# A change to a kernel

A Trainium2 kernel in raw Bass. Each change is traced through the code before it is run; then its result is given, and at the end why.

## The inputs

From the reference program:

~~~python
D_MODEL = 1024
BATCH = 1
SEQ = 256
DEPTH = 2
CTX_LEN = 256
GRID_W = 64
CHUNK = 64
CONV_W = 5
EPS = 1e-6
SSD_HEAD_DIM = 64
SSD_INNER = D_MODEL
SSD_HEADS = SSD_INNER // SSD_HEAD_DIM
SSD_GROUPS = 2
SSD_STATE = 128
SSD_CONV_DIM = SSD_INNER + 2 * SSD_GROUPS * SSD_STATE
GLA_HEADS = 4
GLA_KEY = D_MODEL // 2
GLA_VAL = D_MODEL
GLA_DK = GLA_KEY // GLA_HEADS
GLA_DV = GLA_VAL // GLA_HEADS
GLA_GATE_RANK = 16
GLA_GATE_NORM = 16.0
GDN_DK = 128
GDN_DV = 128
GDN_QK_HEADS = D_MODEL // GDN_DK
GDN_V_HEADS = 2 * GDN_QK_HEADS
GDN_KEY = GDN_QK_HEADS * GDN_DK
GDN_VAL = GDN_V_HEADS * GDN_DV
GDN_CONV_DIM = 2 * GDN_KEY + GDN_VAL
D_FF = ((8 * D_MODEL + 3 * 256 - 1) // (3 * 256)) * 256
EV_SPLITS = (SSD_INNER, SSD_CONV_DIM, SSD_HEADS, SSD_HEADS,
             GLA_KEY, GLA_KEY, GLA_VAL, GLA_VAL, GLA_GATE_RANK, GLA_GATE_RANK)
EV_IN = sum(EV_SPLITS)
EV_OUT = SSD_INNER + GLA_VAL
OD_IN = sum(OD_SPLITS)
OD_OUT = GDN_VAL
~~~

The reference program's inputs, by name, type and shape:

~~~text
x: float32 [1, 256, 1024]
c: float32 [1, 1024]
ctx: float32 [1, 256, 1024]
c_ctx: float32 [1024]
mod_w: float32 [2, 1024, 6144]
mod_b: float32 [2, 6144]
norm_mix: float32 [2, 1024]
norm_ffn: float32 [2, 1024]
ffn_w1: float32 [2, 1024, 2816]
ffn_w3: float32 [2, 1024, 2816]
ffn_w2: float32 [2, 2816, 1024]
ev_w_in: float32 [1, 1024, 5696]
ssd_conv_w: float32 [1, 5, 1536]
ssd_conv_b: float32 [1, 1536]
ssd_dt_bias: float32 [1, 2, 16]
ssd_a_log: float32 [1, 2, 16]
ssd_d: float32 [1, 16]
ssd_norm: float32 [1, 1024]
gla_gate_w: float32 [1, 2, 16, 512]
gla_gate_b: float32 [1, 2, 512]
gla_norm: float32 [1, 256]
ev_w_out: float32 [1, 2048, 1024]
od_w_in: float32 [1, 1024, 6208]
gdn_conv_w: float32 [1, 5, 4096]
gdn_dt_bias: float32 [1, 2, 16]
gdn_a_log: float32 [1, 2, 16]
gdn_norm: float32 [1, 128]
od_w_out: float32 [1, 2048, 1024]
final_norm: float32 [1024]
~~~

## The kernel

This version passes the check below. Parts that the changes do not touch are left out, as marked.

~~~python
from contextlib import ExitStack
import numpy as np
import concourse.bass as bass
from concourse import mybir
P = 128
F32 = mybir.dt.float32
ALU = mybir.AluOpType
ACT = mybir.ActivationFunctionType
AX_X = mybir.AxisListType.X
D = 1024
KC = D // P
CTX = 256
LAT = 256
T = CTX + LAT
# ... lines 15 to 20 left out
D_FF = ((8 * D + 3 * 256 - 1) // (3 * 256)) * 256
FC = D_FF // P
# ... lines 23 to 35 left out
CB = 256
RING = 3
# ... lines 38 to 45 left out
    at = 0
# ... lines 47 to 71 left out
def constants():
# ... lines 73 to 81 left out
    for b in range(LEV):
        same = (t >> b) == (x >> b)
        high = ((x >> b) & 1) == 1
        out[:, CI["lvl0"] + b] = same & np.where(high, t <= x, t > x)
        out[:, CI["lvl1"] + b] = same & np.where(high, t < x, t >= x)
# ... lines 87 to 111 left out
    return out
MOD_FIRST = 4
LATE = 12 - MOD_FIRST
FIRST = 2 * MOD_FIRST
MOD1_EARLY = 4
MOD1_SLOTS = (1, 2, 3, 4, 5, 6, 6, 7, 7, 8, 9, 10, 11, 12, 13, 14)
LATE_AT = {("xbc", 0): (0,), ("xbc", 1): (1,), ("xbc", 2): (2,), ("xbc", 3): (3,), ("xbc", 4): (4,), ("xbc", 5): (5,),
# ... lines 119 to 130 stand in the diff
        self.stages = {}
        self.n_out = 0
        self.n_used = 0
        self.n_rows = 0
        self.n_z = 0
        self.seven = {}
        self.down = {}
    def block(self, stage, cols, kc, outs_end, group_of=None):
# ... lines 139 to 141 left out
        elif outs_end in ("up", "down"):
            release = (outs_end, group_of)
        elif outs_end is None:
            self.n_rows += 1
            release = ("rows", self.n_rows)
        elif outs_end:
# ... lines 148 to 154 left out
    def stage(self, name, pieces):
        groups = []
        for parts, outs in pieces:
            first = self.n_out
            ids = [self.block(name, cols, kc, outs if i == len(parts) - 1 else 0)
                   for i, (cols, kc) in enumerate(parts)]
            groups.append((ids, first))
        self.stages[name] = groups
def make_plan():
    p = Plan()
    def sevens(name):
        for j in range(*SEVENS[name]):
            p.seven[name, j] = p.block(name, CB, KC, "up", (name, j))
    def downs(name):
        pairs = DOWN_PAIRS[name]
        p.down[name] = [p.block(name, CB, 2 * pairs[k % len(pairs)], "down", (name, k)) for k in range(len(pairs) * (D // CB))]
    def layer_tail(i):
        downs(f"out{i}")
        p.stage(f"ff{i}", [([(CB, KC)], 2)] * PLAIN[i])
        sevens(f"up{i}")
        downs(f"dn{i}")
    def with_late(name, n):
        groups = []
        for g in range(n):
            p.stage(name, [([(CB, KC)], 2)])
            groups += p.stages[name]
            for half in LATE_AT.get((name, g), ()):
                p.late.append(p.block("late", 2 * CB, KC // 2, None if half % 2 else 0))
# ... lines 183 to 185 left out
    with_late("xbc", XBC_T // 2)
    p.stage("small0", [([(64, KC)], 2)])
    p.late.append(p.block("late", 2 * CB, KC // 2, 0))
    with_late("qk0", 4)
    p.stage("z0", [([(CB, KC)], "z")] * 4)
    with_late("v0", 4)
    with_late("r0", 4)
# ... lines 193 to 200 stand in the diff
def pack_weights(w):
    slots = []
    def put(mat, r0, kc, c0, cols):
        a = np.zeros((P, KC * CB), mat.dtype)
        part = mat[r0:r0 + kc * P, c0:c0 + cols].reshape(kc, P, cols).transpose(1, 0, 2)
        a[:, :kc * cols] = part.reshape(P, kc * cols)
        slots.append(a)
# ... lines 208 to 224 left out
    def tail(i, w_out):
        wide(w_out, 0, D // CB, (KC, KC))
        for j in range(FC):
# ... lines 228 to 275 left out
def backbone(nc, x_in, w_in, cols_in, rows_in, gate_in, const_in, out):
    plan = make_plan()
    ctx = ExitStack()
    with ctx:
        def sb(name, shape):
            name += "_sb"
            return ctx.enter_context(nc.sbuf_tensor(name, shape, F32))
        def sem(name):
            return ctx.enter_context(nc.semaphore(name))
        xT = sb("xT", [P, KC, T])
        hT = sb("hT", [P, KC, T])
        ring = sb("ring", [P, RING, KC * CB])
# ... lines 288 to 298 left out
        ws = sb("ws", [P, 9216])
        arena = sb("arena", [P, 20480])
        extra = sb("extra", [P, 3072])
# ... lines 302 to 308 left out
        def area(where, start, *dims):
            n = int(np.prod(dims))
            a = where[:, start:start + n]
            assert start + n <= where.shape[1], (start, dims)
            names = "abcd"[:len(dims)]
            if len(dims) == 1:
                return a
            kw = {names[i]: dims[i] for i in range(len(dims) - 1)}
            return a.rearrange(f"p ({' '.join(names)}) -> p {' '.join(names)}", **kw)
# ... lines 318 to 328 left out
        raw = area(ws, 0, 2, 2, CTX + 2 * PAD)
        conv = area(ws, 1040, 2, T)
        conv_out = area(ws, 2064, 2, T)
        mod_row = area(arena, 0, MOD_FIRST * 512)
        first_home = area(arena, 4096, FIRST, KC * CB)
        late_row = wide[:, 0, :]
        hidden = area(arena, 0, FC, T)
        gate_act = ws[:, 0:T]
        mixT = area(arena, 0, 16, T)
        sides = area(arena, FC * T, 4, 4, CTX)
        first_copy, second_copy, fourth_copy, gate_near, gate_far, up_near, up_far = (ws[:, 512 + CTX * n:512 + CTX * (n + 1)] for n in range(7))
        weight_sums = area(ws, 2304, 2, 4, 4 * P)
        hidden_sums = [area(where, at, HALF_FC, CTX) for where, at in ((extra, 0), (arena, FC * T + 4 * KC // 2 * CTX), (ws, 6400))]
        UP_COPIES = (first_copy, second_copy, fourth_copy)
        UP_SUMS = [weight_sums[:, n] for n in range(2)]
        p1_copy, u2_sum, u3_sum, u4_sum = (ws[:, 512 + CTX * n:512 + CTX * (n + 1)] for n in range(4))
        down_out = [ws[:, at:at + T] for at in (0, 1536)]
        OUT_SUMS = [[area(arena, at, 4, 4 * P) for at in ats] for ats in ((16384, 8192), (4096, 6144))]
        OUT_SIDES = [[[area(arena, at, 4, CTX) for at in ats] for ats in two]
                     for two in (((18432, 19456, 10240), (12288, 13312, 14336)), ((8192, 9216, 10240), (11264, 12288, 13312)))]
        z0 = area(arena, 0, TT, D)
        x0 = area(arena, 8192, TT, D)
        y0 = area(arena, 12288, TT, D)
        bT = area(arena, 16384, SSD_G, T)
        cT = area(arena, 17408, SSD_G, T)
        b_tok = area(arena, 18432, TT, SSD_G * P)
        g_mask = area(ws, 0, 2, SSD_G, TT, P)
        g_decay = area(ws, 2048, 2, 4, P)
        e_seg = area(ws, 3072, 2, 4, P)
        p_seg = area(ws, 4096, 2, 4, P)
        g_dt = area(ws, 5120, 2, 4, P)
        xw = [area(w, at, SSD_H, SSD_P) for w, at in ((ws, 6144), (extra, 1024))]
        ytmp = area(ws, 7168, 512)
        st0 = area(ws, 8192, SSD_G, 512)
        KEYS_AFTER = 2048
        q0 = area(arena, 4096, TT, GLA_H, P)
        k0 = area(arena, 4096 + KEYS_AFTER, TT, GLA_H, P)
        v0 = area(arena, 8192, TT, D)
        r0 = area(arena, 12288, TT, D)
        gk = area(arena, 16384, TT, 2, 512)
        o0 = hT[:, :, :].rearrange("p a b -> p (a b)").rearrange("p (a b) -> p a b", a=TT)
        qk = [area(ws, 2048 * i, 8, 2, P) for i in range(3)]
        att0 = area(ws, 6144, 2, 2, P)
        kdec0 = area(ws, 6656, 3, 2 * P)
        st_gla = area(ws, 7424, 2, 2, GLA_DV)
        mod_piece = area(extra, 2048, 512)
        mod1_home = hT[:, :, :].rearrange("p a b -> p (a b)").rearrange("p (a b) -> p a b", a=2)
        k_tok0 = area(extra, 0, TT, 512)
# ... lines 377 to 381 left out
        gtmp = area(ws, 0, 1024)
        gate = extra[0:2 * RANK + 1, 2048:3072]
        q1 = const[:, CI["lvl0"]:CI["lvl0"] + 16, :].rearrange("p a b -> p (a b)").rearrange("p (h t) -> p h t", h=QK_H)
        k1 = area(arena, 0, QK_H, T)
        k_tok1 = area(arena, 4096, TT, D)
        v1 = area(arena, 8192, TT, 2 * D)
        z1 = area(arena, 16384, 2, 2 * D)
        o1 = hT[:, :, :].rearrange("p a b -> p (a b)").rearrange("p (a b) -> p a b", a=2)
        mixT1 = area(arena, 0, 16, LAT)
# ... lines 391 to 396 left out
        g_state = area(ws, 0, 2, V_H, P)
        g_inv = (area(ws, 4096, 32, 64), area(ws, 6144, 32, 64))
        g_r = (area(ws, 8192, 4, P), area(extra, 2560, 4, P))
        g_vn = area(ws, 8704, 4, P)
# ... lines 401 to 406 left out
        homes = ((ws[:, 0:2048], ws[:, 2048:4096], ws[:, 6144:8192]),
                 (extra[:, 0:2048], ws[:, 2048:4096], ws[:, 0:2048]),
                 (ring[:, 0, :], ring[:, 1, :], ring[:, 2, :]),
                 (extra[:, 0:2048], ring[:, 1, :], ring[:, 2, :]))
# ... lines 411 to 420 left out
        rs_k = arena[:, 16384:20480]
        rs_q = ws[:, 4096:6144]
# ... lines 423 to 473 left out
        OFF_SECOND = {13: 2, 21: 3}
        OFF_TAKEN = {0: 1, 14: 2, 22: 3}
        def chunk(c):
            s, cc = c // 4, c % 4
            ty, ab = cc // 2, (0, 1, 1, 0)[cc]
            return ty, ab, 2 * s + ab, ty * 4 + 2 * s + ab
# ... lines 480 to 491 stand in the diff
        def unit_weights(stage, j):
            n = plan.seven[stage, j]
            return n, ring[:, (n - FIRST) % RING, :].rearrange("p (k c m n) -> p k c m n", k=2, c=4, m=2)
        def unit_sums(stage, j):
            return SEVEN_HOMES[stage][1][unit_no(stage, j) % 2]
        def unit_bank(stage, j):
            return SEVEN_BANKS[stage][0][unit_no(stage, j) % 2]
# ... lines 499 to 502 left out
        def down_block(stage, k):
            n, part = plan.down[stage][k], down_part(stage, k)[1]
            pairs = DOWN_PAIRS[stage][part]
            a = ring[:, (n - FIRST) % RING, 0:2 * pairs * CB].rearrange("p (k c m n) -> p k c m n", k=2, c=pairs, m=2)
            return n, pairs, sum(DOWN_PAIRS[stage][:part]), a
        def down_sums(stage, k):
            if stage.startswith("out"):
                return OUT_SUMS[int(stage[3:])][k % 2]
            return weight_sums[:, (unit_no(f"up{stage[2:]}", FC - 1) + 1 + k) % 2]
        def down_products(stage, k, bank=4):
            return 4 * (DOWN_AT[stage] + k) + bank
        def down_banks(g):
            return ((0, 1, 2, (3, 0)), (4, 6, 7, (3, CTX)))[g % 2]
        def down_tokens(stage, q):
            if stage.startswith("dn"):
                return hidden[:, q, int(stage[2:]) * CTX:T], hidden[:, HALF_FC + q, int(stage[2:]) * CTX:T]
            mixed_ = mixT if stage == "out0" else mixT1
            c = q // 4 * KC + q % 4
            return mixed_[:, c, :], mixed_[:, c + 4, :]
        def down_side(stage, n, q):
# ... lines 523 to 525 left out
            return half_width(OUT_SIDES[i][q // 4][n][:, q % 4, :], i)
        def group_no(stage):
            return list(DOWN_PAIRS).index(stage) * (D // CB)
        def done_at(stage, g, tiles=0):
# ... lines 530 to 557 left out
        s_w = [sem(f"weights_ready{i}") for i in range(RING)]
        s_first = [sem(f"first_weights_ready{i}") for i in range(FIRST)]
# ... lines 560 to 566 left out
        S = {n: sem(n) for n in """
            ab_ln ab_raw beta c_ready decay dt_ln dt_raw edge edge_sums eps_set final_ready gk
            gk_ln gk_raw gl_ready gla_att gla_exp gla_far gla_kdec gla_lv gla_masked gla_near gla_out
            gla_qk gla_scores gla_taken gla_zeroed h_ready hidden k_tok k_tok1 k_tr k_tr1 l2_ln l2_mul l2_rs
            l2_sq l2_sum merged gated_last mix_rs mix_transposed mixed banks_zeroed mod_columns mod_copied mod_rows mod_taken mod1_used rows_copied rows_spread rs scaled
# ... lines 572 to 574 left out
        conv_sems = {stage: {n: sem(f"{n}_{stage}") for n in "conv padded silu tr tr_taken".split()}
                     for stage in ("xbc", "qkv")}
# ... lines 577 to 579 left out
        G = {n: sem(f"gdn_{n}") for n in """
            dec seg exp kk mul mask r_init r_out z z_copied off inv diag
            ks r v_added x vs_taken vn_taken sd s s_scaled q q_scaled q_taken o o_taken
            """.split()}
        def up_counts():
            made, copied, added = [], [], []
            for stage, (first, end) in SEVENS.items():
# ... lines 587 to 589 left out
                for j in range(first, end):
# ... lines 591 to 593 left out
                    made += [("p1", stage, j + 1)] if j + 1 < end else []
                    made += [("p3", stage, j), ("p4", stage, j)]
                    copied += [("u2", stage, j), ("u4", stage, j)]
                    copied += [("near", stage, j)] if gated else []
                    copied += [("p1", stage, j + 1)] if j + 1 < end else []
# ... lines 599 to 602 left out
            return [{name: n + 1 for n, name in enumerate(names)} for names in (made, copied, added)]
        U = {n: sem(f"up_{n}") for n in "products copies adds sums sides".split()}
        W = {n: sem(f"down_{n}") for n in "products sums paired copied added".split()}
        PRODUCT, COPY, ADD = up_counts()
        block = ctx.enter_context(nc.Block())
# ... lines 608 to 614 left out
            def link(ins):
                own(ins.then_inc(steps, 1), steps)
            return link, own
        def out_of(stage, g, f=0):
            return plan.stages[stage][g][1] + f
        CONVS = {"xbc": dict(tiles=XBC_T, n_tr=10, q_tiles=0, w="conv_w0"),
                 "qkv": dict(tiles=32, n_tr=32, q_tiles=8, w="conv_w1")}
# ... lines 622 to 635 left out
        NORM_AT = {"mix0": (0, 0), "ffn0": (1, 16), "mix1": (2, 32), "ffn1": (3, 48), "fin": (4, 56)}
        DOWN_OF = {"ffn0": "out0", "mix1": "dn0", "ffn1": "out1", "fin": "dn1"}
        MIX_AT = {"ssd": (0, 0, 1), "gla": (8, 8, 2), "gdn": (16, 12, 1)}
        NORMS = {"mix0": (0, 0, 0), "ffn0": (0, 1, 0), "mix1": (1, 0, 0), "ffn1": (1, 1, 1), "fin": (None, None, 1)}
        @block.sync
        def _(sp):
            consts = const_in.rearrange("p (a b) -> p a b", b=P)
            out1 = plan.down["out1"][0]
# ... lines 644 to 647 left out
            for n, (ncol, kc, release) in enumerate(plan.blocks):
                if n == plan.stages["ff0"][0][0][0]:
                    sp.wait_ge(S["gla_taken"], 16)
# ... lines 651 to 667 left out
                if n >= FIRST + RING:
# ... lines 669 to 671 left out
                    else:
                        sp.wait_ge({"done": s_done, "used": s_used, "rows": S["late_rows"], "z": S["z_done"], "up": U["products"], "down": W["products"]}[kind],
                               PRODUCT[("p4", *value)] if kind == "up" else down_products(*value) if kind == "down" else value)
                sp.dma_start(ring[:, (n - FIRST) % RING, 0:kc * ncol], w_in[n, :, 0:kc * ncol]).then_inc(s_w[(n - FIRST) % RING], 16)
# ... lines 676 to 679 left out
        def _(pe):
# ... lines 681 to 684 left out
            def block_ready(n):
                pe.wait_ge(s_w[(n - FIRST) % RING], 16 * ((n - FIRST) // RING + 1))
# ... lines 687 to 689 left out
            def chunk_ready(tag, c):
                n = 2 - NORMS[tag][2]
                pe.wait_ge(S["h_ready"], NORM_AT[tag][1] + (c + 1) * n)
            def late_half(n):
                if n % 2 == 0 and n not in (0, 10):
                    late_columns(n // 2 - 1)
                block = plan.late[n]
# ... lines 697 to 852 left out
            def norm_total(tag):
                lo = NORMS[tag][2] * CTX
                pe.wait_ge(S["square_used"], NORM_AT[tag][0] * KC + KC - 3)
                mm(psum[:, 5, lo:T], ones, wide[:, 2, lo:T], start=True, stop=False).then_inc(S["square_used"], 1)
                for c in (KC - 2, KC - 1):
                    pe.wait_ge(S["square"], NORM_AT[tag][0] * KC + c + 1)
                    mm(psum[:, 5, lo:T], ones, wide[:, c % 2, lo:T], start=False, stop=(c == KC - 1)).then_inc(S["square_used"], 1)
            def norm_sum(tag, c):
                lo = NORMS[tag][2] * CTX
                pe.wait_ge(S["square"], NORM_AT[tag][0] * KC + c + 1)
                mm(psum[:, 5, lo:T], ones, wide[:, c % 2, lo:T], start=(c == 0), stop=(c == KC - 1)).then_inc(S["square_used"], 1)
            def conv_stage(stage):
                C = conv_sems[stage]
                info = CONVS[stage]
                first, end = SEVENS.get(stage, (info["tiles"] // 2,) * 2)
# ... lines 868 to 882 left out
                if first < end:
# ... lines 884 to 887 left out
                    pe.wait_ge(U["copies"], COPY["far", stage, end - 1])
                    pe.wait_ge(U["adds"], ADD["up_near", stage, end - 1])
# ... lines 890 to 964 left out
            def z0_part(n):
                fill, sub = n // 4, n % 4
                g, f, bank = fill // 2, fill % 2, 2 + fill % 2
                block = plan.stages["z0"][g][0][0]
# ... lines 969 to 1032 left out
            def transpose_mix(tag, src, n_tiles, toks, first=0):
                for t in range(first, n_tiles):
                    pe.wait_ge(S["merged"], MIX_AT[tag][1] + t // MIX_AT[tag][2] + 1)
                    if MIX_AT[tag][0] + t - 1 > 0:
                        pe.wait_ge(S["mixed"], MIX_AT[tag][0] + t - 1)
# ... lines 1038 to 1041 left out
            def transpose_heads(pairs):
                for p in pairs:
                    pe.wait_ge(S["merged"], MIX_AT["gdn"][1] + 2 * p + 2)
                    pe.wait_ge(S["gated_last"], p // 2 + 1)
                    pe.wait_ge(S["mixed"], MIX_AT["gdn"][0] + p - 1)
# ... lines 1047 to 1063 left out
            def gla():
# ... lines 1065 to 1071 left out
                def near_levels(p, hh):
# ... lines 1073 to 1082 left out
                    last.then_inc(S["gla_lv"], 1)
                def tile_levels(p):
# ... lines 1085 to 1092 left out
                    last.then_inc(S["gla_lv"], 1)
# ... lines 1094 to 1116 left out
                def outputs(p):
# ... lines 1118 to 1121 left out
                    if p > 0:
                        pe.wait_ge(S["gla_taken"], p)
# ... lines 1124 to 1169 left out
            def downs(stage, tag, meanwhile=None):
# ... lines 1171 to 1174 left out
                for k in range(parts * (D // CB)):
                    block, pairs, at, a = down_block(stage, k)
                    sums = down_sums(stage, k)
# ... lines 1178 to 1180 left out
                    if g == 0 and stage.startswith("dn"):
                        pe.wait_ge(W["paired"], PAIRED_AT[stage] + at + pairs)
                    if part == 0 and g > 1:
                        pe.wait_ge(W["added"], done_at(stage, g - 1))
# ... lines 1185 to 1196 left out
                    if g == 0 and stage.startswith("out"):
                        def side_ready(n):
                            if part == 0:
                                pe.wait_ge(U["sides"], SIDES_AT[stage] + n)
                            else:
                                pe.wait_ge(W["paired"], PAIRED_AT[stage] + 4)
                        product(b0, 0, True, raw_weights(0, 0), lambda q: tokens(q, 0, 0))
                        product(b3, b3_at // CTX, True, raw_weights(1, 0), lambda q: tokens(q, 1, 0))
                        pe.wait_ge(W["sums"], DOWN_AT[stage] + k + 1)
# ... lines 1206 to 1209 left out
                        product(b0, 1, False, summed(2), side(1)).then_inc(W["products"], 1)
                        side_ready(3)
                        product(b1, 0, False, summed(3), lambda q: tokens(q, 0, 1)).then_inc(W["products"], 1)
                        side_ready(4)
                        product(b2, 1, False, raw_weights(1, 1), side(2)).then_inc(W["products"], 2)
                    else:
                        product(b0, 0, True, raw_weights(0, 0), lambda q: tokens(q, 0, 0))
                        pe.wait_ge(W["sums"], DOWN_AT[stage] + k + 1)
                        product(b0, 1, False, summed(2), side(1)).then_inc(W["products"], 1)
                        product(b1, 0, True, summed(3), lambda q: tokens(q, 0, 1))
                        product(b1, 1, False, summed(1), side(0)).then_inc(W["products"], 1)
                        product(b2, 0, True, summed(4), lambda q: tokens(q, 1, 1))
                        product(b2, 1, False, raw_weights(1, 1), side(2)).then_inc(W["products"], 1)
                        if part == 0 and g > 0:
                            pe.wait_ge(W["added"], done_at(stage, g))
                        product(b3, b3_at // CTX, True, raw_weights(1, 0), lambda q: tokens(q, 1, 0)).then_inc(W["products"], 1)
# ... lines 1226 to 1230 left out
            def sevens(stage, after=None):
                first, end = SEVENS[stage]
# ... lines 1233 to 1251 left out
                def p1(j):
# ... lines 1253 to 1255 left out
                    product(common(j), raw_weights(j, 0, 0), raw_tokens(0, 0)).then_inc(U["products"], 1)
                def p2(j):
                    if j > first:
                        pe.wait_ge(U["adds"], ADD["near", stage, j - 1])
                    product(near_bank, raw_weights(j, 0, 1), raw_tokens(1, 0)).then_inc(U["products"], 1)
                def p6(j):
                    if j == first:
                        pe.wait_ge(U["sides"], SIDES_AT[stage] + 1)
                    pe.wait_ge(U["sums"], unit_no(stage, j) + 1)
                    pe.wait_ge(U["copies"], COPY["p1", stage, j])
                    product(common(j), summed(j, 2), side(1), start=False).then_inc(U["products"], 1)
                def p7(j):
                    if j > first:
                        pe.wait_ge(U["adds"], ADD["up_near", stage, j - 1])
                    product(far_bank, summed(j, 3), side(2)).then_inc(U["products"], 1)
                def p5(j):
                    pe.wait_ge(U["copies"], COPY["u2", stage, j])
                    product(common(j), summed(j, 1), side(0), start=False).then_inc(U["products"], 1)
                def p3(j):
                    pe.wait_ge(U["copies"], COPY["u4", stage, j])
                    product(common(j), summed(j, 4), raw_tokens(1, 1), start=False).then_inc(U["products"], 1)
                def p4(j):
                    pe.wait_ge(U["adds"], ADD["up_far", stage, j])
                    product(far_bank, raw_weights(j, 1, 1), side(3), start=False).then_inc(U["products"], 1)
# ... lines 1280 to 1300 left out
            def gdn():
                def item(b, nl):
# ... lines 1303 to 1307 left out
                    if n == 0:
                        pe.wait_ge(S["l2_ln"], 16)
                        pe.wait_ge(S["l2_mul"], 8)
                        pe.wait_ge(conv_sems["qkv"]["tr_taken"], 16)
# ... lines 1312 to 1429 left out
                def state_steps(i):
# ... lines 1431 to 1440 left out
                    last.then_inc(G["sd"], 1)
# ... lines 1442 to 1526 left out
            pe.wait_ge(S["mixed"], 8)
# ... lines 1528 to 1532 left out
            def gla_transposes():
                transpose_mix("gla", o0, 8, TT)
                pe.wait_ge(S["mixed"], 16)
            pe.wait_ge(S["gla_taken"], 16)
# ... lines 1537 to 1541 left out
            def gdn_transposes():
                transpose_heads(range(5, 8))
                pe.wait_ge(S["mixed"], 24)
            transpose_heads(range(5))
            pe.wait_ge(S["mixed"], 20)
# ... lines 1547 to 1549 left out
        def _(act):
# ... lines 1551 to 1570 left out
            def norm(tag):
# ... lines 1572 to 1580 left out
                for c in range(KC):
                    tile_no = c
                    if tag in DOWN_OF:
# ... lines 1584 to 1586 left out
                        act.wait_ge(W["added"], done_at(DOWN_OF[tag], 0, c + 1))
# ... lines 1588 to 1601 left out
                for c in range(KC):
                    for s in range(s_lo, 2):
                        h = hT[:, c, seg(s)]
                        act.wait_ge(S["scaled"], h_before + c * (2 - s_lo) + s - s_lo + 1)
                        own(f(h, h, ACT.Identity, bias=mod[:, i, 24 * which + c, s:s + 1]).then_inc(S["h_ready"], 1), S["h_ready"])
                if tag != "mix1":
                    load_tables(SILU)
            def conv_stage(stage):
# ... lines 1610 to 1627 left out
                first, end = SEVENS.get(stage, (n_tiles // 2,) * 2)
# ... lines 1629 to 1637 left out
                for t in range(2 * first):
# ... lines 1639 to 1643 left out
                    s0, s1 = segs(stage, t)[0], segs(stage, t)[-1] + 1
                    act.wait_ge(s_done, b + 1)
                    f(raw[:, t % 2, s0:s1, PAD:PAD + CTX], psum[:, b % 4, s0 * CTX:T].rearrange("p (s t) -> p s t", t=CTX), ACT.Copy).then_inc(s_drained[b % 4], 1)
# ... lines 1647 to 1652 left out
                for g in range(first, end):
# ... lines 1654 to 1661 left out
                    act.wait_ge(U["products"], PRODUCT["p3", stage, g])
# ... lines 1663 to 1712 left out
            def mixed(tag, n_tiles, at, scale, dest, width):
                for t in range(n_tiles):
                    act.wait_ge(S["mix_transposed"], MIX_AT[tag][0] + t + 1)
                    own(f(dest[:, at + t, :], psum[:, 6 + t % 2, 0:width], ACT.Copy, scale=scale(t)).then_inc(S["mixed"], 1), S["mixed"])
# ... lines 1717 to 1725 left out
            def gla():
# ... lines 1727 to 1740 left out
                def square_sums(p):
                    act.wait_ge(S["gla_taken"], p + 1)
# ... lines 1743 to 1746 left out
                def level_exp(p, i):
                    u = LEVEL_UNITS * p + i
                    k = pair_at(p)[1]
                    act.wait_ge(S["gla_lv"], 3 * p + i // 2 + 1)
# ... lines 1751 to 1801 left out
            def ffn(i):
                lo = i * CTX
                for t in range(PLAIN[i]):
                    b = out_of(f"ff{i}", t, 0)
                    if t > 0:
                        act.wait_ge(S["hidden"], i * FC + t)
# ... lines 1808 to 1812 left out
                for j in range(PLAIN[i], FC):
# ... lines 1814 to 1819 left out
                    act.wait_ge(U["products"], PRODUCT["p3", stage, j])
# ... lines 1821 to 1824 left out
            def first_copied(stage, j):
                act.wait_ge(U["products"], PRODUCT["p1", stage, j])
# ... lines 1827 to 1829 left out
            def second_copied(stage, j):
                act.wait_ge(U["products"], PRODUCT["p6", stage, j])
# ... lines 1832 to 1834 left out
            def fourth_copied(stage, j):
                act.wait_ge(U["products"], PRODUCT["p5", stage, j])
                copied(stage, j, SEVEN_HOMES[stage][2][2])
            def down_copies(stage, g):
                width = slice(0, (2 - int(stage[-1])) * P)
                k = (g + 1) * len(DOWN_PAIRS[stage]) - 1
                act.wait_ge(W["products"], down_products(stage, k, 1))
                if g > 0:
                    act.wait_ge(W["added"], done_at(stage, g))
                own(f(p1_copy[:, width], psum[:, down_banks(g)[0], width], ACT.Copy).then_inc(W["copied"], 1), W["copied"])
# ... lines 1845 to 1867 left out
            def gdn():
# ... lines 1869 to 1913 left out
                def take(i):
# ... lines 1915 to 1921 left out
                    if c >= 4:
                        if i == 31:
                            act.wait_ge(G["sd"], 28)
# ... lines 1925 to 1958 left out
                def head_scales(first, end):
                    link(f(stat[:, first:end], stat[:, first:end], ACT.Ln, scale=1.0 / GDN_DV, bias=eps_col[:, 0:1]))
                    own(f(stat[:, first:end], stat[:, first:end], ACT.Exp, scale=-0.5).then_inc(S["mix_rs"], 1), S["mix_rs"])
# ... lines 1962 to 2041 left out
            norm("mix1")
            gdn_inputs()
            conv_stage("qkv")
            gdn()
            for p in range(8):
                act.wait_ge(S["mix_transposed"], MIX_AT["gdn"][0] + p + 1)
                own(f(mixT1[:, 2 * p:2 * p + 2, :].rearrange("p a b -> p (a b)"), psum[:, 6 + p % 2, :], ACT.Copy,
                      scale=cl("gdn_norm")).then_inc(S["mixed"], 1), S["mixed"])
# ... lines 2050 to 2052 left out
        @block.vector
        def _(dve):
            link, own = in_order(dve, steps["dve"])
            V = nc.vector
            def tt(o, a, b, op):
                return V.tensor_tensor(o, a, b, op)
            def stt(o, a, sc, b, op0, op1):
                return V.scalar_tensor_tensor(out=o, in0=a, scalar=sc, in1=b, op0=op0, op1=op1)
            def ts(o, a, s1, s2, op0, op1=None):
                return V.tensor_scalar(o, a, s1, s2, op0, op1) if op1 else V.tensor_scalar(o, a, s1, None, op0)
# ... lines 2063 to 2090 left out
            def norm(tag):
                i, which, s_lo = NORMS[tag]
                dve.wait_ge(S["rs"], NORM_AT[tag][0] + 1)
                for c in range(KC):
                    for s in range(s_lo, 2):
                        x, r, h = xT[:, c, seg(s)], wide[:, 2, seg(s)], hT[:, c, seg(s)]
# ... lines 2097 to 2099 left out
                        if tag == "mix1" and s == 1:
# ... lines 2101 to 2108 left out
            def l2_taken(p):
                for i in (2 * p, 2 * p + 1):
                    dve.wait_ge(S["l2_sum"], i + 1)
                    own(copy(l2_rs(i), psum[:, 4 + i % 2, l2_span(i)]).then_inc(S["l2_ln"], 1), S["l2_ln"])
            def conv_stage(stage):
# ... lines 2114 to 2126 left out
                own(V.memset(ws[:, 0:1040], 0.0).then_inc(C["padded"], 1), C["padded"])
                first, end = SEVENS.get(stage, (info["tiles"] // 2,) * 2)
                def taps(t):
                    if t - 1 > 0:
                        dve.wait_ge(C["silu"], t - 1)
                    s0, s1 = segs(stage, t)[0], segs(stage, t)[-1] + 1
                    o = conv[:, t % 2, s0 * CTX:T].rearrange("p (s t) -> p s t", t=CTX)
                    for k in range(TAPS):
                        a = raw[:, t % 2, s0:s1, k:k + CTX]
# ... lines 2136 to 2138 left out
                        elif k == 0:
# ... lines 2140 to 2146 left out
                def besides(t):
                    if stage == "qkv" and t in (28, 30):
# ... lines 2149 to 2151 left out
                    if stage == "qkv" and t == 29:
                        l2_scaled(KEYS_SCALED[t])
                    if stage == "qkv" and t == 6:
                        dve.wait_ge(S["edge"], 2)
                        own(ts(neg_eg, eg, -1.0, None, ALU.mult).then_inc(S["neg_eg"], 1), S["neg_eg"])
                    if stage == "xbc" and t in (6, 9):
                        late_taken(t // 9)
                for t in range(2 * first):
                    drained(dve, out_of(stage, t // 2, t % 2))
                    taps(t)
                    besides(t)
                for g in range(first, end):
                    near_bank, far_bank = SEVEN_BANKS[stage][2], SEVEN_BANKS[stage][1]
                    one, two, four = (half_width(a, 0) for a in SEVEN_HOMES[stage][2])
                    dve.wait_ge(U["products"], PRODUCT["p2", stage, g])
                    dve.wait_ge(U["copies"], COPY["p1", stage, g])
                    own(tt(raw_halves(0)[0], one, half_width(psum[:, near_bank, :], 0), ALU.add).then_inc(U["adds"], 1), U["adds"])
                    dve.wait_ge(U["products"], PRODUCT["p7", stage, g])
                    dve.wait_ge(U["copies"], COPY["u4", stage, g])
                    own(tt(raw_halves(1)[1], four, half_width(psum[:, far_bank, :], 0), ALU.add).then_inc(U["adds"], 1), U["adds"])
                    if stage == "qkv" and g >= 10:
                        l2_taken(g - 10)
# ... lines 2174 to 2176 left out
                    dve.wait_ge(U["products"], PRODUCT["p4", stage, g])
# ... lines 2178 to 2180 left out
                if stage == "qkv":
                    l2_taken(6)
                    l2_taken(7)
# ... lines 2184 to 2256 left out
            def gate_taken(j):
                dve.wait_ge(S["gk_ln"], j + 1)
                own(stt(gk[:, j], psum[:, 4:6, :], 0.0, gtmp.rearrange("p (a b) -> p a b", a=2), ALU.min, ALU.subtract).then_inc(S["gk"], 1), S["gk"])
            def gla():
# ... lines 2261 to 2286 left out
                def taken(p):
# ... lines 2288 to 2292 left out
                    elif k == 3:
# ... lines 2294 to 2296 left out
                    elif k < 3:
# ... lines 2298 to 2300 left out
                    own(ins.then_inc(S["gla_taken"], 1), S["gla_taken"])
# ... lines 2302 to 2325 left out
                        weigh(p + 1)
                    attention(p)
                    if p % 2 == 0 and 0 < p <= 2 * MOD1_EARLY:
                        mod1_taken(p // 2 - 1)
                    if p > 0:
                        taken(p - 1)
# ... lines 2332 to 2337 stand in the diff
                        o = o0[:, j, h * GLA_DV:(h + 1) * GLA_DV]
                        ins = stt(o, o, stat[:, j * 4 + h:j * 4 + h + 1], r0[:, j, h * GLA_DV:(h + 1) * GLA_DV], ALU.mult, ALU.mult)
                        if j == TT - 1:
# ... lines 2341 to 2356 stand in the diff
                    pair_sums(stage, q)
                downs(stage, 2)
            def token_sums(i):
                lo = i * CTX
                dve.wait_ge(S["h_ready"], NORM_AT[f"ffn{i}"][1] + KC * (2 - i))
                halves_ = hT[:, :, lo:T].rearrange("p (k c) (s u l) -> p k u c s l", k=2, u=2, l=P)
                b11, b12, b21, b22 = (halves_[:, k, u] for k in range(2) for u in range(2))
                t1, t2, t3, t4 = (sides[:, n, :, 0:(2 - i) * P].rearrange("p c (s l) -> p c s l", l=P) for n in range(4))
                link(tt(t1, b12, b11, ALU.subtract))
                link(tt(t2, b22, t1, ALU.subtract))
                tt(t3, b22, b12, ALU.subtract)
                tt(t4, b21, t2, ALU.subtract).then_inc(U["sides"], 1)
                dve.wait_ge(U["sides"], SIDES_AT[f"up{i}"] + 1)
            def added_weights(i, j):
                stage = f"up{i}"
                block, a = unit_weights(stage, j)
                s1, s2, s3, s4 = (unit_sums(stage, j)[:, m, :].rearrange("p (c n) -> p c n", n=P) for m in range(4))
                dve.wait_ge(s_w[(block - FIRST) % RING], 16 * ((block - FIRST) // RING + 1))
                if j > PLAIN[i] + 1:
                    dve.wait_ge(U["products"], PRODUCT["p4", stage, j - 2])
                link(tt(s1, a[:, 0, :, 1, :], a[:, 1, :, 1, :], ALU.add))
                link(tt(s2, s1, a[:, 0, :, 0, :], ALU.subtract))
                tt(s3, a[:, 0, :, 0, :], a[:, 0, :, 1, :], ALU.subtract)
                tt(s4, a[:, 1, :, 0, :], s2, ALU.subtract).then_inc(U["sums"], 1)
                dve.wait_ge(U["sums"], unit_no(stage, j) + 1)
            def up(i):
                stage, width = f"up{i}", slice(0, (2 - i) * P)
                for j in range(PLAIN[i], FC):
                    near, far = token_halves(hidden[:, j, i * CTX:T], i)
                    if j + 1 < FC:
                        added_weights(i, j + 1)
                    else:
                        down_added_weights(f"dn{i}", 0)
                    dve.wait_ge(U["products"], PRODUCT["p2", stage, j])
                    dve.wait_ge(U["copies"], COPY["p1", stage, j])
                    own(tt(gate_near[:, width], first_copy[:, width], psum[:, 7, width], ALU.add).then_inc(U["adds"], 1), U["adds"])
                    dve.wait_ge(U["products"], PRODUCT["p7", stage, j])
# ... lines 2394 to 2397 left out
                    dve.wait_ge(U["products"], PRODUCT["p4", stage, j])
# ... lines 2399 to 2402 left out
            def pair_sums(stage, q):
                i = int(stage[-1])
                (b11, b12), (b21, b22) = (token_halves(a, i) for a in down_tokens(stage, q))
                t1, t2, t4 = (down_side(stage, n, q) for n in range(3))
                link(tt(t1, b12, b11, ALU.subtract))
                link(tt(t2, b22, t1, ALU.subtract))
                tt(b12, b22, b12, ALU.subtract)
                own(tt(t4, b21, t2, ALU.subtract).then_inc(W["paired"], 1), W["paired"])
            def down_added_weights(stage, k):
                block, pairs, at, a = down_block(stage, k)
                s1, s2, s3, s4 = (down_sums(stage, k)[:, m, 0:pairs * P].rearrange("p (c n) -> p c n", n=P) for m in range(4))
# ... lines 2414 to 2421 stand in the diff
                tt(s4, a[:, 1, :, 0, :], s2, ALU.subtract).then_inc(W["sums"], 1)
                dve.wait_ge(W["sums"], DOWN_AT[stage] + k + 1)
            def down_taken(stage, g):
                i = int(stage[-1])
                k = (g + 1) * len(DOWN_PAIRS[stage]) - 1
                b0, b1, b2, (b3, half) = down_banks(g)
# ... lines 2428 to 2433 left out
                def added(t, out):
                    at = 16 if stage.startswith("out") else 40
                    for s in range(i, 2):
                        x, y = xT[:, t, seg(s)], out[:, (s - i) * CTX:(s - i + 1) * CTX]
                        if stage == "out1":
# ... lines 2439 to 2441 left out
                    own(ins.then_inc(W["added"], 1), W["added"])
                dve.wait_ge(W["copied"], group_no(stage) + g + 1)
                link(tt(u2_sum[:, width], p1_copy[:, width], psum[:, b0, second], ALU.add))
                dve.wait_ge(W["products"], down_products(stage, k, 2))
# ... lines 2446 to 2448 left out
                dve.wait_ge(W["products"], down_products(stage, k, 3))
# ... lines 2450 to 2452 left out
                dve.wait_ge(W["products"], down_products(stage, k, 4))
                link(tt(c11, half_width(p1_copy, i), half_of(b3, own_half), ALU.add))
                added(2 * g, down_out[0])
            def downs(stage, begun=1):
                parts = len(DOWN_PAIRS[stage])
                for k in range(parts * (D // CB)):
                    if k + 1 >= begun and k + 1 < parts * (D // CB):
                        down_added_weights(stage, k + 1)
                    if k % parts == parts - 1:
                        down_taken(stage, k // parts)
            def ffn(i):
                lo = i * CTX
                token_sums(i)
                added_weights(i, PLAIN[i])
                for t in range(PLAIN[i]):
# ... lines 2468 to 2475 left out
            def gdn():
# ... lines 2477 to 2495 left out
                def eliminate(b, ks):
                    lane_m, lane_r = lanes(b)
                    for k in ks:
# ... lines 2499 to 2501 left out
                        link(tt(lane_r[:, 0:k, k:32], lane_r[:, 0:k, k:32], tmp, ALU.subtract))
                def from_lanes(b):
# ... lines 2504 to 2507 left out
                    elif b == 3:
# ... lines 2509 to 2511 left out
                def update(i):
                    c, g = i // 4, i % 4
                    ty, ab, j, e = chunk(c)
                    dve.wait_ge(G["sd"], i + 1)
# ... lines 2516 to 2522 left out
                    for d in DIRS:
# ... lines 2524 to 2526 left out
                        elif d == 0:
# ... lines 2528 to 2618 left out
            norm("mix1")
# ... lines 2620 to 2641 left out
            conv_stage("qkv")
# ... lines 2643 to 2647 left out
        @block.gpsimd
        def _(pool):
            link, own = in_order(pool, steps["pool"])
            G_ = nc.gpsimd
            def tt(o, a, b):
                return G_.tensor_tensor(o, a, b, ALU.mult)
# ... lines 2654 to 2657 left out
            def norm_squares(tag):
                n, lo = NORM_AT[tag][0], NORMS[tag][2] * CTX
                for c in range(1, KC - 2):
                    pool.wait_ge(S["square"], n * KC + c + 1)
                    G_.tensor_tensor(wide[:, 2, lo:T], wide[:, 2, lo:T], wide[:, c % 2, lo:T], ALU.add).then_inc(S["square_used"], 1)
# ... lines 2663 to 2671 left out
            def gdn():
                def lanes_init(b):
# ... lines 2674 to 2678 left out
                    link(G_.memset(lane_r_flat(b), 0.0))
                    own(G_.tensor_copy(lane_r_flat(b)[:, 0:1024:33], b_lane[:, 2 * ty + s]).then_inc(G["r_init"], 1), G["r_init"])
# ... lines 2681 to 2712 left out
                own(G_.memset(g_inv[0].rearrange("p a b -> p (a b)"), 0.0).then_inc(S["inv_zeroed"], 1), S["inv_zeroed"])
                lanes_init(1)
                pool.wait_ge(G["inv"], 1)
                own(G_.memset(g_inv[1].rearrange("p a b -> p (a b)"), 0.0).then_inc(S["inv_zeroed"], 1), S["inv_zeroed"])
# ... lines 2717 to 2720 left out
                    if i in TO_LANES and i > 4:
                        lanes_init(TO_LANES[i])
                    if slot_item(i) and slot_item(i)[1] >= 4:
                        mask(*slot_item(i))
                pool.wait_ge(S["mix_rs"], 3)
                for g in range(4):
                    o = o1[:, 1, 4 * g * P:4 * (g + 1) * P]
# ... lines 2728 to 2789 stand in the diff
    import concourse.bacc as bacc
    from concourse.bass_utils import run_bass_kernel_spmd
    w = {n: np.asarray(a) for n, a in inputs.items()}
    xT = np.concatenate([w["ctx"][0], w["x"][0]]).T.reshape(KC, P, T).transpose(1, 0, 2).reshape(P, -1)
    arrays = {"x": xT, "w": pack_weights(w), "cols": pack_columns(w), "rows": pack_rows(w),
              "gate": pack_gate(w), "consts": np.concatenate([constants(), gdn_masks()], 1).reshape(P, -1)}
    arrays = {n: np.ascontiguousarray(a) for n, a in arrays.items()}
# ... lines 2797 to 2803 left out
~~~

## The check

Each version is built for the chip and then run in the instruction-level simulator with its race detector on. The run must end, and the outputs must be finite and agree with the reference within bounds. A version can fail by a data race, a semaphore race, a deadlock, NaN or inf, wrong values, a read of memory that it has not written, or a refusal by the build. The simulator fills memory that was never written with NaN and refuses most reads of bytes that still belong to an earlier tile. The race detector takes semaphore waits and drains, with what follows from them, as order. Queue order serves between TensorE's matmuls and transposes, except in the row-tile case below; on another engine it does not order a compute instruction's write after an earlier compute instruction's read, whatever the distance. It also counts as data races, when nothing orders them, two engines on one PSUM bank and 32-partition quadrant, reads included; two matmuls from different row tiles of one tiling mode into one bank and quadrant; and two Pool instructions in which different Q7 cores both read or both write the same 16 partitions, the cores being counted from each operand's start partition. A wait on an engine's compute instruction covers its earlier compute instructions. Most reads of SBUF or PSUM bytes last written under another tensor's name are refused, padding included.

## Change 1, to the kernel above

~~~diff
--- before.py
+++ after.py
@@ -119,12 +119,12 @@
            ("small0", 0): (6,), ("qk0", 0): (7,), ("qk0", 1): (8,), ("qk0", 2): (9,), ("v0", 3): (10, 11),
            ("r0", 0): (12,), ("r0", 1): (13,), ("r0", 2): (14,), ("r0", 3): (15,)}
 PLAIN = (1, 1)
-SEVENS = {"up0": (PLAIN[0], FC), "qkv": (4, 16), "up1": (PLAIN[1], FC)}
+SEVENS = {"up0": (PLAIN[0], FC), "up1": (PLAIN[1], FC)}
 HALF_FC = FC // 2
 DOWN_PAIRS = {"out0": (4, 4), "dn0": (4, 4, HALF_FC - 8), "out1": (4, 4), "dn1": (4, 4, HALF_FC - 8)}
 DOWN_AT = {name: sum(len(DOWN_PAIRS[n]) for n in list(DOWN_PAIRS)[:k]) * (D // CB) for k, name in enumerate(DOWN_PAIRS)}
 PAIRED_AT = {"out0": 0, "dn0": 4, "out1": 4 + HALF_FC, "dn1": 8 + HALF_FC}
-SIDES_AT = {"out0": 0, "up0": 4, "qkv": 5, "out1": 6, "up1": 10}
+SIDES_AT = {"out0": 0, "up0": 4, "out1": 5, "up1": 9}
 class Plan:
     def __init__(self):
         self.blocks = []
@@ -193,8 +193,7 @@
     p.stage("mod1", [([(2 * CB, KC // 2)] * 2, None)] * MOD1_EARLY)
     layer_tail(0)
     p.stage("small1", [([(64, KC)], 1)])
-    p.stage("qkv", [([(CB, KC)], 2)] * SEVENS["qkv"][0])
-    sevens("qkv")
+    p.stage("qkv", [([(CB, KC)], 2)] * 16)
     p.stage("z1", [([(CB, KC)], 1)] * 8)
     layer_tail(1)
     return p
@@ -480,12 +479,9 @@
         def batch(b):
             s, ty = b // 2, b % 2
             return s, ty, ty * 4 + 2 * s
-        QKV_SIDES = area(arena, 4096, 4, 4, CTX)
-        QKV_SUMS = [area(where, at, 4, 4 * P) for where, at in ((ws, 6144), (extra, 0))]
-        QKV_COPIES = [ws[:, 8192 + CTX * n:8192 + CTX * (n + 1)] for n in range(3)]
-        SEVEN_HOMES = {"up0": (sides, UP_SUMS, UP_COPIES), "qkv": (QKV_SIDES, QKV_SUMS, QKV_COPIES), "up1": (sides, UP_SUMS, UP_COPIES)}
-        SEVEN_BANKS = {"up0": ((4, 6), 5, 7), "qkv": ((0, 2), 1, 3), "up1": ((4, 6), 5, 7)}
-        LATENTS_ONLY = {"up0": 0, "qkv": 0, "up1": 1}
+        SEVEN_HOMES = {"up0": (sides, UP_SUMS, UP_COPIES), "up1": (sides, UP_SUMS, UP_COPIES)}
+        SEVEN_BANKS = {"up0": ((4, 6), 5, 7), "up1": ((4, 6), 5, 7)}
+        LATENTS_ONLY = {"up0": 0, "up1": 1}
         UNITS = [(stage, j) for stage in SEVENS for j in range(*SEVENS[stage])]
         def unit_no(stage, j):
             return UNITS.index((stage, j))
@@ -2332,6 +2328,7 @@
                 taken(15)
                 mix_gain(1)
                 own(copy(stat[:, 30:31], stat[:, 30:31]).then_inc(S["summed"], 1), S["summed"])
+                out_sums(0)
                 dve.wait_ge(S["mix_rs"], 2)
                 for h in range(GLA_H):
                     for j in range(TT):
@@ -2341,16 +2338,20 @@
                             own(ins.then_inc(S["merged"], 1), S["merged"])
                         else:
                             link(ins)
+            def out_sums(i):
+                mixed_ = (mixT, mixT1)[i]
+                down_added_weights(f"out{i}", 0)
+                dve.wait_ge(S["mixed"], (8, 20)[i])
+                halves_ = mixed_[:, 0:KC, :].rearrange("p (m c) (s u l) -> p m u c s l", m=2, u=2, l=P)
+                b11, b12, b21, b22 = (halves_[:, m, u] for m in range(2) for u in range(2))
+                t1, t2, t4 = (OUT_SIDES[i][0][n][:, :, 0:(2 - i) * P].rearrange("p c (s l) -> p c s l", l=P) for n in range(3))
+                for n, (o, x, y) in enumerate(((t1, b12, b11), (t2, b22, t1), (b12, b22, b12), (t4, b21, t2))):
+                    tt(o, x, y, ALU.subtract).then_inc(U["sides"], 1)
+                    dve.wait_ge(U["sides"], SIDES_AT[f"out{i}"] + n + 1)
             def out_begun(i):
                 stage = f"out{i}"
                 if i == 1:
-                    dve.wait_ge(S["mixed"], 20)
-                    halves_ = mixT1[:, 0:KC, :].rearrange("p (m c) (u l) -> p m u c l", m=2, l=P)
-                    b11, b12, b21, b22 = (halves_[:, m, u] for m in range(2) for u in range(2))
-                    t1, t2, t4 = (OUT_SIDES[1][0][n][:, :, 0:P] for n in range(3))
-                    for n, (o, x, y) in enumerate(((t1, b12, b11), (t2, b22, t1), (b12, b22, b12), (t4, b21, t2))):
-                        tt(o, x, y, ALU.subtract).then_inc(U["sides"], 1)
-                        dve.wait_ge(U["sides"], SIDES_AT[stage] + n + 1)
+                    out_sums(1)
                 down_added_weights(stage, 1)
                 for q in range(4, 8):
                     dve.wait_ge(S["mixed"], (8 + q + 1, 16 + (8 + q % 4 + 4) // 2 + 1)[i])
@@ -2414,8 +2415,6 @@
                 dve.wait_ge(s_w[(block - FIRST) % RING], 16 * ((block - FIRST) // RING + 1))
                 if k > 1:
                     dve.wait_ge(W["products"], down_products(stage, k - 2))
-                elif stage.startswith("out"):
-                    dve.wait_ge(W["sums"], DOWN_AT[stage] + 1)
                 link(tt(s1, a[:, 0, :, 1, :], a[:, 1, :, 1, :], ALU.add))
                 link(tt(s2, s1, a[:, 0, :, 0, :], ALU.subtract))
                 tt(s3, a[:, 0, :, 0, :], a[:, 0, :, 1, :], ALU.subtract)
@@ -2728,62 +2727,13 @@
                     link(tt(o, o, z1[:, 1, 4 * g * P:4 * (g + 1) * P]))
                     o = o.rearrange("p (a b) -> p a b", b=P)
                     own(tt(o, o, bc(stat[:, 16 + 4 * g:20 + 4 * g], 2, P)).then_inc(S["gated_last"], 1), S["gated_last"])
-            def token_sums(stage, tag):
-                pool.wait_ge(S["h_ready"], NORM_AT[tag][1] + KC * 2)
-                halves_ = hT[:, :, :].rearrange("p (k c) (s u l) -> p k u c s l", k=2, u=2, l=P)
-                b11, b12, b21, b22 = (halves_[:, k, u] for k in range(2) for u in range(2))
-                t1, t2, t3, t4 = (SEVEN_HOMES[stage][0][:, n].rearrange("p c (s l) -> p c s l", l=P) for n in range(4))
-                link(G_.tensor_tensor(t1, b12, b11, ALU.subtract))
-                link(G_.tensor_tensor(t2, b22, t1, ALU.subtract))
-                G_.tensor_tensor(t3, b22, b12, ALU.subtract)
-                G_.tensor_tensor(t4, b21, t2, ALU.subtract).then_inc(U["sides"], 1)
-                pool.wait_ge(U["sides"], SIDES_AT[stage] + 1)
-            def first_out_weights(stage):
-                block, pairs, at, a = down_block(stage, 0)
-                s1, s2, s3, s4 = (down_sums(stage, 0)[:, m, 0:pairs * P].rearrange("p (c n) -> p c n", n=P) for m in range(4))
-                pool.wait_ge(s_w[(block - FIRST) % RING], 16 * ((block - FIRST) // RING + 1))
-                link(G_.tensor_tensor(s1, a[:, 0, :, 1, :], a[:, 1, :, 1, :], ALU.add))
-                link(G_.tensor_tensor(s2, s1, a[:, 0, :, 0, :], ALU.subtract))
-                G_.tensor_tensor(s3, a[:, 0, :, 0, :], a[:, 0, :, 1, :], ALU.subtract)
-                G_.tensor_tensor(s4, a[:, 1, :, 0, :], s2, ALU.subtract).then_inc(W["sums"], 1)
-                pool.wait_ge(W["sums"], DOWN_AT[stage] + 1)
-            def ssd_sums():
-                halves_ = mixT[:, 0:KC, :].rearrange("p (m c) (s u l) -> p m u c s l", m=2, u=2, l=P)
-                b11, b12, b21, b22 = (halves_[:, m, u] for m in range(2) for u in range(2))
-                t1, t2, t4 = (OUT_SIDES[0][0][n].rearrange("p c (s l) -> p c s l", l=P) for n in range(3))
-                for n, (o, x, y) in enumerate(((t1, b12, b11), (t2, b22, t1), (b12, b22, b12), (t4, b21, t2))):
-                    if n == 3:
-                        pool.wait_ge(S["gla_taken"], 16)
-                    G_.tensor_tensor(o, x, y, ALU.subtract).then_inc(U["sides"], 1)
-                    pool.wait_ge(U["sides"], SIDES_AT["out0"] + n + 1)
-            def added_weights(stage):
-                first, end = SEVENS[stage]
-                for j in range(first, end):
-                    block, a = unit_weights(stage, j)
-                    s1, s2, s3, s4 = (unit_sums(stage, j)[:, m, :].rearrange("p (c n) -> p c n", n=P) for m in range(4))
-                    pool.wait_ge(s_w[(block - FIRST) % RING], 16 * ((block - FIRST) // RING + 1))
-                    if j > first + 1:
-                        pool.wait_ge(U["products"], PRODUCT["p4", stage, j - 2])
-                    link(G_.tensor_tensor(s1, a[:, 0, :, 1, :], a[:, 1, :, 1, :], ALU.add))
-                    link(G_.tensor_tensor(s2, s1, a[:, 0, :, 0, :], ALU.subtract))
-                    G_.tensor_tensor(s3, a[:, 0, :, 0, :], a[:, 0, :, 1, :], ALU.subtract)
-                    G_.tensor_tensor(s4, a[:, 1, :, 0, :], s2, ALU.subtract).then_inc(U["sums"], 1)
-                    pool.wait_ge(U["sums"], unit_no(stage, j) + 1)
-            pool.wait_ge(S["mixed"], 8)
-            pool.wait_ge(S["gla_lv"], 48)
-            first_out_weights("out0")
-            ssd_sums()
             norm_squares("ffn0")
             norm_squares("mix1")
-            token_sums("qkv", "mix1")
-            added_weights("qkv")
             pool.wait_ge(S["beta_lanes"], 1)
             pool.wait_ge(s_masks, 16)
             pool.wait_ge(S["edge"], 2)
             pool.wait_ge(conv_sems["qkv"]["tr_taken"], 16)
             gdn()
-            pool.wait_ge(G["sd"], 28)
-            first_out_weights("out1")
             norm_squares("ffn1")
             norm_squares("fin")
 def kernel(**inputs):
~~~

### Trace

1. Hunks in order.
- Lines 119-127: "qkv" leaves SEVENS and SIDES_AT; the out1 base goes 6→5 and up1 10→9 (U["sides"]).
- Line 193: sixteen plain qkv blocks with outs_end 2 replace 4 plain and 12 "up" blocks.
- Line 480: QKV_SIDES, QKV_SUMS and QKV_COPIES go, with the qkv rows of SEVEN_HOMES, SEVEN_BANKS and LATENTS_ONLY.
- Line 2332: `out_sums(0)` is called on VectorE inside gla, between the `S["summed"]` increment and the mix_rs wait.
- Line 2341: `out_sums` is defined; `out_begun(1)` calls `out_sums(1)`.
- Line 2414: the wait on W["sums"] for "out" stages goes from `down_added_weights`.
- Line 2728: the Pool helpers, their calls and the waits mixed 8, gla_lv 48 and sd 28 go.

2. Sides counts. out0 gives 4 increments (n=0..3, waits 1..4). up0's `token_sums(0)` gives one, waiting 4+1=5. out1 then gives 4, waiting 5+0+1=6 up to 9. up1 waits 9+1=10. Each total equals the sum of increments so far, so the new bases fit the removal of qkv's single increment.

3. Blocks. qkv had 4 + 12 = 16 blocks and now has 16, so z1, out1 and all later block numbers keep their ring slot. What changes is the release kind: blocks 4..15 are now released as plain outputs. n_out grows by 2*12=24, a multiple of 4, so the bank index b % 4 of later outputs is unchanged.

4. W["sums"]. DOWN_AT is out0 0, dn0 8, out1 20, dn1 28. `down_added_weights("out0", 0)` increments to 1 and waits for 0+0+1. Then k=1 follows on the same engine and waits for 2. For out1, k=0 waits for 21 after 8+12 earlier sums. The removed elif had ordered VectorE's k=1 after Pool's k=0; now one engine makes both, with its own wait after each. TensorE still waits `DOWN_AT[stage] + k + 1`. Consistent.

5. Does `out_sums(0)` overwrite live bytes? OUT_SUMS[0][0] is arena 16384..18432; OUT_SIDES[0][0] is 18432, 19456 and 10240, 1024 words each. The first three lie in gk (16384..20480), the last in v0 (8192..12288). Pool formerly guarded gk by gla_lv 48 and t4 by gla_taken 16. VectorE now arrives after `taken(15)`, which consumes TensorE's output for pair 15. The exact wait is in lines left out, but TensorE's outputs come after its level matmuls, and a wait on an engine's compute instruction covers its earlier compute instructions. The printed order supports this. b11..b22 are mixT chunks 0..7 (arena 0..4096), guarded by `dve.wait_ge(S["mixed"], 8)`. The in-place b12 step comes after t1 and t2 have each been waited for.

6. Can that placement stall? VectorE waits there for out0's block 0 in the ring. The mod1 blocks precede it, and VectorE's `mod1_taken` calls are at p = 2, 4, 6, 8, all before pair 15. TensorE's printed `pe.wait_ge(S["mixed"], 8)` shows that the eight ssd tiles do not depend on gla's end. No cycle shows.

7. `out_sums(1)`: the weights go to arena 4096..6144, inside k_tok1 (4096..8192). Pool used to wait `G["sd"]` 28. On VectorE, `update(i)` has `dve.wait_ge(G["sd"], i + 1)`; with updates through i = 27 this gives 28. The last update's index is in lines left out. The sides at 8192.. were already written from here after mixed 20. Nothing new is found.

8. Operands of the moved work: tensor_tensor subtract and add, SBUF operands all starting at partition 0, so the quadrant-difference hang the Trainium skill describes for two SBUF inputs does not arise.

9. Now the conv stage with qkv absent from SEVENS. `first, end = SEVENS.get(stage, (info["tiles"] // 2,) * 2)` gives (16, 16), as tiles is 32. The plain loop `for t in range(2 * first)` runs t = 0..31: drained, taps(t), besides(t). The loop `for g in range(first, end)` is range(16, 16), with no trips. What did that loop carry besides the seven-product adds? Printed inside it: `if stage == "qkv" and g >= 10: l2_taken(g - 10)`. Formerly g = 10..15 gave l2_taken(0)..l2_taken(5), and after the loop came `l2_taken(6)` and `l2_taken(7)`. That is eight calls of two tiles each.

10. Does something in the new path replace the six calls? `besides(t)` has printed qkv conditions for t = 28, 30, 29 and 6 (lines 2149-2151 are left out); the diff does not touch it. Since besides already served the passing version, calls to l2_taken there would have duplicated the eight calls just counted. No hunk falls in that region: the line offset is -4 both after line 480 and at line 2332. So l2_taken(0)..(5) are lost.

11. Follow the count. `l2_taken(p)` does, for i = 2p and 2p+1, `own(copy(...).then_inc(S["l2_ln"], 1), ...)`. Before: 8 × 2 = 16. Now: only i = 12, 13, 14, 15, so 4. TensorE's gdn `item` has, for n == 0, `pe.wait_ge(S["l2_ln"], 16)`. The value 16 equals exactly the sixteen printed increments of the old code, so no other source is needed or shown. With at most 4, TensorE waits for ever before its first gdn item.

12. The stall may come earlier: l2_taken(6) starts with `dve.wait_ge(S["l2_sum"], 13)`. The sums alternate over banks 4 + i % 2, so the producer must wait for earlier copies before reusing a bank; those lines are left out. If it does wait, sum 2 never starts and VectorE stops there as well. Either branch ends in a standstill, since nobody later raises l2_ln.

13. Other symptoms of the same loss: l2_rs for tiles 0..11 would stay uncopied, so a later reader could see stale or unwritten data. If `l2_scaled` at t = 29 reads l2_rs before the stall, it normally waits on a chain from l2_ln, in lines left out. Left-out lines naming qkv in SEVEN tables outside `if first < end:` would be a build error, but none is printed.

14. Weighing. Layer 0's moved work and the counts hold on the printed lines. The certain fault is the missing l2_taken(0..5): S["l2_ln"] reaches 4 while TensorE needs 16, on every schedule. The forecast is a deadlock in layer 1, at the end of the qkv convolution or at gdn's first item. A race or an unwritten read earlier is possible but unshown.

Verdict before the run: it deadlocks (chance of passing: 4 in 100).

### Result

The version deadlocked.

~~~text
DeadlockException: Deadlock detected!
simulate(): machine quiescent with 10 timeline(s) still parked — deadlock:
  Core 0: DVE waits for ACT, ACT waits for PE, PE waits for DVE.
  Core 0: DVE is stuck at I-14646 (EventSemaphore, just before kernel.py:2058): bank_drained3 (Sem117) is 16 and must be >= 17. ACT I-10687 (Activation, kernel.py:1549) would add 1, but comes 4 instructions after I-10680, where ACT is stuck; 4 more instructions would add to it.
  Core 0: ACT is stuck at I-10680 (Activation, kernel.py:1549): l2_sum (Sem162) is 2 and must be >= 3. PE I-4636 (Matmult, kernel.py:678) would add 1, but PE is stuck at it; 13 more instructions would add to it.
  Core 0: PE is stuck at I-4636 (Matmult, kernel.py:678): l2_ln (Sem158) is 0 and must be >= 1. DVE I-14815 (TensorCopy, kernel.py:2060) would add 1, but comes 92 instructions after I-14646, where DVE is stuck; 3 more instructions would add to it.
  Core 0: PL is stuck at I-17097 (EventSemaphore, just before kernel.py:2652): tr_taken_qkv (Sem214) is 4 and must be >= 16. DVE I-14658 (TensorCopy, kernel.py:2060) would add 1, but comes 7 instructions after I-14646, where DVE is stuck; 11 more instructions would add to it.
  Core 0: SP is stuck at I-274 (DMACopy, kernel.py:671): gemm_done (Sem113) is 67 and must be >= 69. PE I-4649 (Matmult, kernel.py:678) would add 1, but comes 11 instructions after I-4636, where PE is stuck; 19 more instructions would add to it.
~~~

## Trying a fix

Steps 9 to 12 found this fault. PE is stuck with l2_ln at 0 needing 1, and DVE's first such copy lies 92 instructions on; l2_sum stays at 2, so ACT cannot drain bank 3 for DVE. The lost calls 0 to 5 must be made again, the early ones interleaved with the plain loop's tiles.

~~~diff
--- before.py
+++ after.py
@@ -2156,4 +2156,6 @@
                     drained(dve, out_of(stage, t // 2, t % 2))
                     taps(t)
+                    if stage == "qkv" and t >= 22 and t % 2 == 0:
+                        l2_taken(t // 2 - 11)
                     besides(t)
                 for g in range(first, end):
@@ -2176,4 +2178,5 @@
                     besides(2 * g + 1)
                 if stage == "qkv":
+                    l2_taken(5)
                     l2_taken(6)
                     l2_taken(7)
~~~

Tiles 22, 24, 26, 28 and 30 now take pairs 0 to 4, and pairs 5, 6 and 7 follow the loop, so l2_ln reaches 16 again. Pair 0 comes before the drain of tile 26, where VectorE likely stood. The risk lies in the left-out hooks: a wait in besides(28) or besides(30) may need a later pair, or a sum may come only after a later tile. Layer 1's moved out sums could also race. Chance of passing: 62 in 100.

The patched version deadlocked.

~~~text
DeadlockException: Deadlock detected!
simulate(): machine quiescent with 10 timeline(s) still parked — deadlock:
  Core 0: DVE waits for ACT, ACT waits for PE, PE waits for DVE.
  Core 0: DVE is stuck at I-14646 (EventSemaphore, just before kernel.py:2058): bank_drained3 (Sem117) is 16 and must be >= 17. ACT I-10687 (Activation, kernel.py:1549) would add 1, but comes 4 instructions after I-10680, where ACT is stuck; 4 more instructions would add to it.
  Core 0: ACT is stuck at I-10680 (Activation, kernel.py:1549): l2_sum (Sem162) is 2 and must be >= 3. PE I-4636 (Matmult, kernel.py:678) would add 1, but PE is stuck at it; 13 more instructions would add to it.
[cut]
~~~

### A second try, on top of the first

The run shows that the first cause was right but its patch fell short. DVE stops at the same I-14646, so no new copy precedes that wait: the first call, placed at tile 22, comes too late. PE still needs l2_ln >= 1 for its third sum, ACT needs l2_sum >= 3 four instructions before its drain, and DVE needs that drain. The rest is cut. The first message gave tr_taken_qkv 4 of 16, which likely means tiles 16 to 19 were taken two tiles behind, so DVE likely waits for tile 22 itself. The dropped loop called l2_taken(g - 10) in the unit of tiles 2g and 2g + 1. This repair keeps that pace: pair 0 at tile 20, pair 5 at tile 30, with pairs 6 and 7 left to the printed tail.

~~~diff
--- before.py
+++ after.py
@@ -2156,6 +2156,6 @@
                     drained(dve, out_of(stage, t // 2, t % 2))
                     taps(t)
-                    if stage == "qkv" and t >= 22 and t % 2 == 0:
-                        l2_taken(t // 2 - 11)
+                    if stage == "qkv" and t >= 20 and t % 2 == 0:
+                        l2_taken(t // 2 - 10)
                     besides(t)
                 for g in range(first, end):
@@ -2178,5 +2178,4 @@
                     besides(2 * g + 1)
                 if stage == "qkv":
-                    l2_taken(5)
                     l2_taken(6)
                     l2_taken(7)
~~~

Six calls at tiles 20, 22 up to 30 and two after the loop give l2_ln 16 in the old order, each before its unit's besides calls. Pair 0 now precedes the wait for tile 22, which frees the third sum. Left-out hooks may still need another order within a unit, and layer 1's moved out sums, whose G["sd"] wait went with Pool, are untested. The match with the old pace outweighs these. Chance of passing: 77 in 100.

The patched version passed the check.

The run confirms that six calls from tile 20 close the standstill and that the moved sums run in both layers; it was not run on a chip. The patch cures the fault and gives up no part of the change. The first forecast's "the drain of tile 26, where VectorE likely stood" was a guess at left-out lines and is false: the unmoved I-14646 precedes even the call at tile 22. Tile 22 remains likely, unprinted. No hunk was tested alone.

## Why change 1 failed

The rule comes from the code: each queue runs in order, so a copy must stand before the drains that depend on it, and the number of copies alone is not enough. Before the change, `l2_taken(g - 10)` inside each unit of the seven-product loop from g = 10 on kept the pace and, with the two calls after the loop, the count. A chip would be harmed too: these are plain semaphore waits that nothing can satisfy.

The trace in hindsight. Steps 9 to 11 decided it: zero trips, calls 0..5 lost, 4 increments in the code against 16.

Step 12 is false in "VectorE stops there as well", said of `l2_taken(6)`'s wait for l2_sum 13: VectorE stops earlier, at the drain wait for bank_drained3 17. Its other half was right: TensorE stops at the third sum. Step 11's "waits for ever before its first gdn item" is false: TensorE is stuck in the convolution with l2_ln 0 against 1. Step 14's "at the end of the qkv convolution or at gdn's first item" misses likewise. So does its "`S["l2_ln"]` reaches 4 while TensorE needs 16": the four increments stand in the code, but VectorE stops before them.

Step 13's stale copies are absent from the patched version, which makes all eight calls. Steps 3, 5, 6, 7 and 12 leaned on left-out lines; the passing run supports the moved out0 and out1 sums.

To carry over. When a stage is taken out of a table that sets loop bounds, list everything the emptied loop carried besides its main work, and recount each semaphore those side calls raise against its waits. A replacement call must also stand early enough in its queue, before the waits that depend on it.
